# A change to a kernel

A Trainium2 kernel in raw Bass. Each change is traced through the code before it is run; then its result is given, and at the end why.

## The inputs

From the reference program:

~~~python
D_MODEL = 1024
BATCH = 1
SEQ = 256
DEPTH = 2
GRID_W = 64
CTX_LEN = 256
D_FF = ((8 * D_MODEL // 3 + 255) // 256) * 256
HALF_STEP = 0.5
N_MOD = 9
RMS_EPS = 1e-6
NEG_INF = -1e30
CONV_CH = D_MODEL // 4
CONV_K = 3
POOL_CH = D_MODEL // 4
POOL_WINDOWS = (2, 4, 8, 16)
POOL_GROUP = POOL_CH // 4
NA_HEAD_DIM = 64
NA_CH = D_MODEL // 2
NA_HEADS = NA_CH // NA_HEAD_DIM
NA_KH_MAX = 8
NA_KW = 16
NA_QC = 16
NA_KB = NA_QC + NA_KW - 1
D_MIX = CONV_CH + POOL_CH + NA_CH
OFF_B = CONV_CH
OFF_C = 2 * CONV_CH
OFF_P = 3 * CONV_CH
OFF_Q = 3 * CONV_CH + POOL_CH
OFF_K = OFF_Q + NA_CH
OFF_V = OFF_K + NA_CH
D_IN = OFF_V + NA_CH
DEPTH_2 = 1
D_MIX_2 = D_MODEL
RET_HEADS = 4
RET_DK = 128
RET_DV = 128
RET_CHUNK = 128
NSA_HEADS = 8
NSA_KV_GROUPS = 2
NSA_HPG = NSA_HEADS // NSA_KV_GROUPS
NSA_DH = 64
CMP_LEN = 32
CMP_STRIDE = 16
CMP_HID = 256
SEL_BLOCK = 64
SEL_TOPN = 16
WINDOW = 512
Q_BLOCK = 128
FORCED_SCORE = 1e9
ROPE_THETA = 10000.0
PEER_HEADS = 8
PEER_NKEYS = 128
def setup_inputs(seed=0):
    out = dict(first_inputs(seed))
    for name, value in second_inputs(seed + 1).items():
        if name != "x":
            out[name + "_2"] = value
    return out
def setup_inputs(seed=0):
    import zlib
    import numpy as np
    out = dict(_drawn_inputs(seed))
    spreads = {}
    factors = {'b_mod': 3.187,
     'norm_g': 4.059,
     'rpb': 8.0,
     'b_ada_2': 3.094,
     'g_norm_mix_2': 7.786,
     'pe_cmp_k_2': 8.0,
     'pe_cmp_v_2': 7.004,
     'w_cmp_k1_2': 3.443,
     'b_cmp_k1_2': 8.0,
     'w_cmp_k2_2': 3.182,
     'b_cmp_v1_2': 41.377,
     'g_norm_ffn_2': 6.626,
     'g_norm_final_2': 7.736}
    for name, (base, spread) in spreads.items():
        noise = np.random.default_rng([zlib.crc32(name.encode()), seed]).standard_normal(out[name].shape)
        drawn = base * np.exp(spread * noise) if base else spread * noise
        out[name] = __import__('jax').numpy.asarray(drawn.astype(out[name].dtype))
    for name, factor in factors.items():
        out[name] = (out[name] * factor).astype(out[name].dtype)
    return out
~~~

## The kernel

This version passes the check below. Parts that the changes do not touch are left out, as marked.

~~~python
from contextlib import ExitStack
import numpy as np
import concourse.bass as bass
from concourse import mybir
F32 = mybir.dt.float32
F32R = mybir.dt.float32r
U32 = mybir.dt.uint32
ALU = mybir.AluOpType
ACT = mybir.ActivationFunctionType
AX = mybir.AxisListType.X
P = 128
D = 1024
KT = D // P
S = 256
T2 = 2 * S
LAYERS = 2
D_FF = 2816
# ... lines 18 to 23 stand in the diff
TINY = float(np.finfo(np.float32).tiny)
NS = 4
UNIT = KT * P
# ... lines 27 to 29 left out
FFN_UNITS = 2 * FT + KT * len(HIDDEN)
FIRST_UNITS = 2 * KT // 2
# ... lines 32 to 42 left out
PH, TOPK, NK = 8, 16, 128
# ... lines 44 to 46 left out
    at = 0
# ... lines 48 to 57 left out
    at = 0
# ... lines 59 to 66 left out
        self.sem, self.base = sem, base
    def at(self, n):
        return n + self.base
class Signal:
    def __init__(self, ctx, nc, name):
        self.sem = ctx.enter_context(nc.semaphore(name))
        self.base = 0
    def at(self, n):
        return n + self.base
    def passed(self, n):
        self.base += n
    def take(self, n):
        span = Span(self.sem, self.base)
        self.base += n
        return span
class Stream:
# ... lines 83 to 85 left out
        self.hi = ctx.enter_context(nc.sbuf_tensor("weight_hi", [P, 2, UNIT], F32R))
        self.lo = ctx.enter_context(nc.sbuf_tensor("weight_lo", [P, 2, UNIT], F32R))
# ... lines 88 to 93 left out
    def take(self, n):
        view = Units(self, self.g0)
        self.g0 += n
        return view
    def used_at(self, k):
        return 2 * k + 2 * (self.g0 + 1)
    def round(self, act, c, j, halves=(0, 1)):
        g = self.g0 + j
        for i in halves:
# ... lines 103 to 108 left out
            nc.scalar.activation(self.hi[:, g % 2, h], self.ring[:, g % NS, h], ACT.Copy).then_inc(self.rounded, 1)
# ... lines 110 to 130 left out
    def load(self, eng, lo, hi):
        hi = min(hi, self.total)
        first = 0
        for src, n in self.segments:
            a, b = max(lo, first), min(hi, first + n)
            if a < b:
# ... lines 137 to 143 left out
                for g in range(a + NS * cycles, b):
                    if g >= NS:
                        eng.wait_ge(self.split, 2 * (g - NS + 1))
                    eng.dma_start(self.ring[:, g % NS, :], src[g - first]).then_inc(self.loaded[g % NS], 16)
# ... lines 148 to 150 left out
class Units(Stream):
    def __init__(self, stream, g0):
        self.nc, self.segments, self.total, self.g0 = stream.nc, stream.segments, stream.total, g0
        self.ring, self.hi, self.lo = stream.ring, stream.hi, stream.lo
        self.loaded, self.rounded, self.split, self.used = stream.loaded, stream.rounded, stream.split, stream.used
    def pair(self, pe, outs, x, ready):
        nc = self.nc
        for kt in range(KT):
            i = kt // (KT // 2)
            if kt % (KT // 2) == 0:
                w = [self.half(pe, 0, j, i) for j in range(2)]
            pe.wait_ge(ready.sem, ready.at(kt + 1))
            b = slice(kt * P - i * HALF, (kt + 1) * P - i * HALF)
            for j in range(2):
                last = product(nc, outs[j], [((w[j][0][:, b], w[j][1][:, b]), x(kt))], start=(kt == 0), stop=(kt == KT - 1))
                if j == 0 and kt % (KT // 2) == KT // 2 - 1:
                    last.then_inc(self.used, 1)
        last.then_inc(self.used, 2)
# ... lines 169 to 172 left out
        last = nc.tensor.matmul(out, a_lo, b_hi, start=False, stop=stop and n == len(pairs) - 1)
    return last
def split_activations(nc, hi, lo, x):
    first = nc.vector.tensor_copy(hi, x)
# ... lines 177 to 182 left out
class Chip:
    def __init__(self, ctx, nc, dram):
        def sb(name, shape, dt=F32):
            return ctx.enter_context(nc.sbuf_tensor(name, shape, dt))
        def sig(name):
            return Signal(ctx, nc, name)
        self.nc, self.dram, self.extra = nc, dram, {}
        self.bank = [ctx.enter_context(nc.psum_tensor(f"bank{b}", [P, 512], F32)) for b in range(8)]
        self.x2 = sb("x2", [P, KT, S])
        self.cols = sb("cols", [P, N_COLS])
        self.silu_c = sb("silu_c", [P, KT, 2])
        self.silu_c2 = sb("silu_c2", [P, KT])
        self.mod_sums = sb("mod_sums", [P, MOD_UNITS, 4])
        self.mods = [sb(f"mod{l}", [P, N_MOD * KT, 2]) for l in range(LAYERS)]
        self.gains = [sb(f"gain{l}", [P, 3, KT, 2]) for l in range(LAYERS)]
        self.half_gates = [sb(f"half_gate{l}", [P, 2, KT, 2]) for l in range(LAYERS)]
        self.mod2 = sb("mod2", [P, 6 * KT])
        self.gain2 = sb("gain2", [P, 2, KT])
# ... lines 201 to 207 stand in the diff
        self.warm, self.norms = sb("warm", [P, 8]), 0
        self.evicted, self.biased, self.x2_there = sig("evicted"), sig("biased"), sig("x2_there")
        self.scaled, self.h_ready = sig("scaled"), sig("h_ready")
        self.dve_step, self.act_step, self.pool_step = sig("dve_step"), sig("act_step"), sig("pool_step")
        self.table, self.loaded_x, self.constants = sig("table"), sig("loaded_x"), sig("constants")
        self.product, self.copied, self.added = sig("product"), sig("copied"), sig("added")
        self.silu_done, self.gated = sig("silu_done"), sig("gated")
        self.mod_loaded = [sig("mod_loaded0"), sig("mod_loaded1")]
        self.hot0, self.hot1, self.spread, self.kept = sig("hot0"), sig("hot1"), sig("spread"), sig("kept")
        self.columns_there = sig("columns_there")
# ... lines 218 to 223 stand in the diff
        self.gates = sb("gates", [P, 2, 24])
        self.nmax4, self.rsum4 = sb("nmax4", [P, 4, 2]), sb("rsum4", [P, 4, 2])
        self.iota = sb("iota", [P, P])
        self.split_in = sig("split_in")
        self.ffn_step = sig("ffn_step")
        self.gelu_done = sig("gelu_done")
        self.scored, self.scores_read, self.maxed = sig("scored"), sig("scores_read"), sig("maxed")
        self.exped, self.probs, self.turned = sig("exped"), sig("probs"), sig("turned")
        self.moved, self.mixed = sig("moved"), sig("mixed")
    def col(self, name, at=0, n=None):
        lo, size = COLS[name]
        return self.cols[:, lo + at:lo + (size if n is None else at + n)]
    def take(self, ctx, width, words):
        sb = lambda name, shape, dt: ctx.enter_context(self.nc.sbuf_tensor(f"{name}_{width}", shape, dt))
        self.hi, self.lo = sb("operand_hi", [P, KT, width], F32R), sb("operand_lo", [P, KT, width], F32R)
        self.arena, self.words = sb("arena", [P, words], F32), words
    def take_more(self, ctx, name, words=0, **more):
        sb = lambda n, shape, dt: ctx.enter_context(self.nc.sbuf_tensor(f"{n}_{name}", shape, dt))
        if words:
            self.extension = sb("extension", [P, words], F32)
        for buffer, (shape, dt) in more.items():
            self.extra[buffer] = sb(buffer, shape, dt)
    def part(self, at, *shape):
        n = int(np.prod(shape))
        if at < self.words:
            assert at + n <= self.words
            flat = self.arena[:, at:at + n]
        else:
            flat = self.extension[:, at - self.words:at - self.words + n]
        if len(shape) == 1:
            return flat
        if len(shape) == 2:
            return flat.rearrange("p (a b) -> p a b", b=shape[1])
        return flat.rearrange("p (a b c) -> p a b c", b=shape[1], c=shape[2])
A_X, A_H, A_RSTD = 0, 4096, 8192
# ... lines 259 to 271 left out
def in_order(eng, signal, instruction):
    signal.passed(1)
    instruction.then_inc(signal.sem, 1)
    eng.wait_ge(signal.sem, signal.base)
class OldNorm:
    def __init__(self, chip, x, h, root, rstd, gain, shift, groups, width, split=True):
        self.chip, self.x, self.h, self.root, self.rstd = chip, x, h, root, rstd
        self.gain, self.shift, self.groups, self.t = gain, shift, groups, width
# ... lines 280 to 283 left out
    def scalar_root(self, act):
# ... lines 285 to 287 left out
        act.wait_ge(c.summed.sem, c.summed.at(1))
# ... lines 289 to 299 left out
    def tensor(self, pe):
# ... lines 301 to 305 left out
        last.then_inc(c.summed.sem, 1)
# ... lines 307 to 327 left out
    def parts(self, dve, kt):
        c, nc, t = self.chip, self.chip.nc, self.t
        dve.wait_ge(c.h_ready.sem, c.h_ready.at(kt + 1))
        first, rest = split_activations(nc, c.hi[:, kt, 0:t], c.lo[:, kt, 0:t], self.h[:, kt, 0:t])
# ... lines 332 to 342 left out
class Norm:
    def __init__(self, chip, x, h, gain, shift, groups, after=None, first=0, by_sums=False):
        self.chip, self.x, self.h, self.gain, self.shift = chip, x, h, gain, shift
        self.groups, self.width, self.after, self.first, self.by_sums = groups, groups[-1][1], after, first, by_sums
        self.hi, self.lo = chip.hi, chip.lo
        self.warm_at = chip.norms
        chip.norms += 1
        self.squared, self.gathered, self.summed = chip.squared.take(KT), chip.gathered.take(0 if by_sums else 1), chip.summed.take(1)
        self.rooted, self.inverted, self.rstd_there = chip.rooted.take(1), chip.inverted.take(1), chip.rstd_there.take(1)
        self.scaled, self.h_ready, self.split_in = chip.scaled.take(KT), chip.h_ready.take(KT), chip.split_in.take(KT)
        self.blocks = self.width // P
    def warm(self, act):
        at = self.warm_at
        self.chip.nc.scalar.activation(self.chip.warm[:, at:at + 1], self.chip.eps[:, 0:1], ACT.Sqrt)
    def square(self, act, kt):
        nc, t = self.chip.nc, self.width
        if self.after:
            act.wait_ge(self.after.sem, self.after.at(self.first + kt + 1))
# ... lines 361 to 370 left out
    def sums(self, pe):
# ... lines 372 to 381 left out
        last.then_inc(self.summed.sem, 1)
    def root(self, act):
        c, nc, n = self.chip, self.chip.nc, self.blocks
        act.wait_ge(self.summed.sem, self.summed.at(1))
# ... lines 386 to 402 left out
        for g, (lo, hi) in enumerate(self.groups):
# ... lines 404 to 416 left out
        for g, (lo, hi) in enumerate(self.groups):
# ... lines 418 to 426 left out
class DoubleNorm(Norm):
# ... lines 428 to 430 left out
        self.final_gain, self.blocks = final_gain, 2 * S // P
        self.ratio = chip.ratio.take(1)
        self.x2_there = chip.x2_there.take(KT)
    def square(self, act, kt):
        nc = self.chip.nc
        act.wait_ge(self.after.sem, self.after.at(self.first + kt + 1))
# ... lines 437 to 439 left out
    def means(self, dve):
        c, nc = self.chip, self.chip.nc
        dve.wait_ge(self.summed.sem, self.summed.at(1))
# ... lines 443 to 458 left out
        nc.vector.scalar_tensor_tensor(c.x2[:, kt, :], self.x[:, kt, 0:S], self.final_gain(kt), c.bank[7][:, 0:S],
                                       ALU.mult, ALU.mult).then_inc(self.x2_there.sem, 1)
# ... lines 461 to 467 stand in the diff
        self.sums = chip.part(A_GATE, 2, 256)
        self.table, self.loaded_x, self.silued = chip.table.take(16), chip.loaded_x.take(16), chip.silued.take(1)
        self.first_summed, self.copied, self.turned = chip.first_summed.take(self.n), chip.copied.take(self.n), chip.turned.take(self.n)
    def sync(self, sp):
        chip, d = self.chip, self.chip.dram
# ... lines 473 to 476 left out
    def gpsimd(self, pool):
        chip, nc, d = self.chip, self.chip.nc, self.chip.dram
# ... lines 479 to 485 stand in the diff
            out=chip.ident[:, :], in_=chip.ident[:, :], compare_op=ALU.not_equal, fill=1.0, base=0,
            pattern=[[-1, P]], channel_multiplier=1).then_inc(chip.constants.sem, 1)
# ... lines 488 to 491 left out
    def tensor(self, pe):
        chip, nc = self.chip, self.chip.nc
        def turn(l):
            pe.wait_ge(self.copied.sem, self.copied.at(l + 1))
            for b in range(2):
                last = nc.tensor.transpose(chip.bank[2][:, 4 * l + 2 * b:4 * l + 2 * b + 2],
                                           self.sums[0:2, l % 2, b * P:(b + 1) * P], chip.ident[0:2, 0:2])
            last.then_inc(self.turned.sem, 1)
# ... lines 500 to 515 left out
    def scalar(self, act):
        chip, nc = self.chip, self.chip.nc
# ... lines 518 to 526 left out
        for l in range(self.n):
            act.wait_ge(self.first_summed.sem, self.first_summed.at(l + 1))
            if l >= 2:
                act.wait_ge(self.turned.sem, self.turned.at(l - 1))
# ... lines 531 to 534 left out
    def vector(self, dve):
        chip, nc = self.chip, self.chip.nc
        dve.wait_ge(self.loaded_x.sem, self.loaded_x.at(16))
        self.norm.invert(dve)
        dve.wait_ge(self.turned.sem, self.turned.at(self.n))
        for b in range(2):
            dst = chip.mod_sums[:, 0:self.n, :].rearrange("p u (g b) -> p u g b", b=2)[:, :, :, b]
            src = chip.bank[2][:, 0:4 * self.n].rearrange("p (u b g) -> p u b g", b=2, g=2)[:, :, b, :]
# ... lines 543 to 547 left out
class Modulation:
    def __init__(self, chip, first, n, groups, early=0):
        self.chip, self.first, self.n, self.groups, self.early = chip, first, n // 2, groups, early
        self.steps = KT * groups
        self.blocks = 4 * groups
        self.w = chip.part(A_MOD, 2, 2 * MOD_UNIT).rearrange("p s (u k n) -> p s u k n", u=2, k=KT)
        self.acc = chip.part(A_ACC, 2, 2, 512)
# ... lines 555 to 560 stand in the diff
            src = self.chip.dram["w_mods"][2 * (2 * i + j) + (self.first + u)].rearrange("p (k n) -> p k n", k=KT)
            pool.dma_start(self.w[:, j, u, :, :], src).then_inc(self.loaded[j].sem, 16)
    def begin(self, pool):
        for j in range(2):
            self.load(pool, 0, j)
    def gpsimd(self, pool):
        c, nc = self.chip, self.chip.nc
        def take(i, j):
            d = 2 * i + j
            pool.wait_ge(self.rounded.sem, self.rounded.at(d + 1))
            if d:
                pool.wait_ge(self.summed.sem, self.summed.at(d))
            n = 512 * self.groups
            nc.gpsimd.tensor_tensor(self.lo[:, 0:n], self.flat(j), self.hi[:, 0:n].bitcast(F32), ALU.subtract)\
                .then_inc(self.halved.sem, 1)
# ... lines 576 to 585 left out
    def accumulate(self, dve, d, quarter):
# ... lines 587 to 592 left out
        for kt in (2 * quarter, 2 * quarter + 1):
            for g in range(self.groups):
# ... lines 595 to 599 left out
                else:
                    dve.wait_ge(self.stepped.sem, self.stepped.at(self.steps * d + ((kt - 1) * self.groups + g + 1)))
                    ins = nc.vector.scalar_tensor_tensor(acc, w, scale, acc, ALU.mult, ALU.add)
                ins.then_inc(self.stepped.sem, 1)
    def round(self, act, d):
        c, nc = self.chip, self.chip.nc
        act.wait_ge(self.stepped.sem, self.stepped.at(self.steps * (d + 1)))
        if d:
            act.wait_ge(self.summed.sem, self.summed.at(d))
        nc.scalar.activation(self.hi[:, 0:512 * self.groups], self.flat(d % 2), ACT.Copy).then_inc(self.rounded.sem, 1)
# ... lines 610 to 631 stand in the diff
    mod, gain, half_gate = chip.mods[layer], chip.gains[layer], chip.half_gates[layer]
    u0 = layer * LAYER_UNITS
    for b in range(2):
        src = chip.mod_sums[:, u0 + lo * KT // 2:u0 + hi * KT // 2, :].rearrange("p u (g b) -> p u g b", b=2)[:, :, :, b]
        bias = chip.col("b_mod", layer * N_MOD * KT + lo * KT + b, (hi - lo) * KT - b)[:, ::2]
        last = nc.vector.tensor_tensor(mod[:, lo * KT + b:hi * KT:2, :], src,
                                       bias.unsqueeze(2).to_broadcast([P, (hi - lo) * KT // 2, 2]), ALU.add)
    in_order(dve, chip.dve_step, last)
# ... lines 640 to 648 left out
def finish_mod2(chip, dve):
    nc = chip.nc
    src = chip.mod_sums[:, LAYERS * LAYER_UNITS:MOD_UNITS, 0:2]
# ... lines 652 to 657 left out
def norm1(chip, layer, i, width, after=None, first=0, by_sums=False):
    groups = [(0, S), (S, T2)][:width // S]
# ... lines 660 to 664 left out
    part = ([P, max(HIDDEN), T2], F32R)
    mod = ([P, 1024], F32R)
    chip.take_more(ctx, name, A_FFN, hidden_hi=part, hidden_lo=part, mod_hi=mod, mod_lo=mod)
class Ffn:
    def __init__(self, chip, stream, layer, which, norm, work=None, finish=None, gate_first=False, mixed_in=None):
        self.chip, self.layer, self.which, self.norm, self.t = chip, layer, which, norm, norm.width
        self.work, self.finish, self.gate_first, self.mixed_in = work, finish, gate_first, mixed_in
        self.x = chip.part(A_X, KT, T2)
        self.hi, self.lo = chip.hi, chip.lo
        self.hid_hi, self.hid_lo = chip.extra["hidden_hi"], chip.extra["hidden_lo"]
        self.gate_buf = chip.part(A_GATE, 2, T2)
        self.units = stream.take(FFN_UNITS)
# ... lines 677 to 695 left out
    def tensor(self, pe):
        chip, units, work, t = self.chip, self.units, self.work, self.t
# ... lines 698 to 702 left out
        for n0, nh, u0, r0, d0, more in self.parts:
            for u in range(2 * nh):
                n, half = n0 + u // 2, u % 2
# ... lines 706 to 708 left out
                    units.chunk(pe, 0, u0 + u, chip.bank[2 * (u // 2 % 2) + half][:, 0:t],
                                lambda kt: (self.hi[:, kt, 0:t], self.lo[:, kt, 0:t]))
# ... lines 711 to 716 stand in the diff
                    pe.wait_ge(self.added.sem, self.added.at(r - 1))
                d = d0 + nh // 2 + n // 4
                final = work and d == work.n
                if final and n == KT - 1:
                    work.sum(pe, d - 1)
                units.chunk(pe, 0, u0 + 2 * nh + n, chip.bank[4 + n % 2][:, 0:t],
                            lambda kt: (self.hid_hi[:, kt, 0:t], self.hid_lo[:, kt, 0:t]), n=nh,
# ... lines 724 to 729 stand in the diff
            self.norm.root(act)
        self.norm.round(act)
        for n0, nh, u0, r0, d0, more in self.parts:
            for u in range(2 * nh):
# ... lines 734 to 738 left out
                        .then_inc(self.silu_done.sem, 1)
                units.round(act, 0, u0 + u + 2, [1])
# ... lines 741 to 751 stand in the diff
                if work and n % 4 == 1 and n // 4 < more and not final:
                    work.round(act, d - 1)
                if final and n == KT // 2:
                    work.round(act, d - 1)
        self.then.square(act, KT - 1)
    def vector(self, dve):
        chip, nc, units, work, t = self.chip, self.chip.nc, self.units, self.work, self.t
# ... lines 759 to 761 left out
        for n0, nh, u0, r0, d0, more in self.parts:
            for u in range(2 * nh):
# ... lines 764 to 766 left out
                if u % 2:
# ... lines 768 to 772 left out
                    first, rest = split_activations(nc, hi, lo, g)
                    first.then_inc(self.ffn_step.sem, 1)
                    dve.wait_ge(self.ffn_step.sem, self.ffn_step.at(2 * n + 2))
                    rest().then_inc(self.gated.sem, 1)
                    units.subtract(dve, 0, u0 + u + 2, [1])
                if work:
                    work.accumulate(dve, d0 + u // NS, j)
# ... lines 780 to 792 stand in the diff
                                                          chip.half_gates[self.layer][:, self.which, n, g:g + 1], self.x[:, n, lo:hi],
                                                          ALU.mult, ALU.add)
                last.then_inc(self.added.sem, 1)
# ... lines 796 to 801 stand in the diff
        self.hi, self.lo = chip.hi, chip.lo
        self.u, self.v = chip.part(A_U, 16, T2), chip.part(A_V, 4, 512)
        self.bias = chip.part(A_BIAS, NA_H * BIAS_ROWS * GRID)
        self.width = [S if last and n < CH_K else T2 for n in range(16)]
        self.units = stream.take(20)
        self.table, self.evicted, self.biased = chip.table.take(48), chip.evicted.take(20), chip.biased.take(1)
    def sync(self, sp):
        chip, d = self.chip, self.chip.dram
        ffn = self.ffn
        sp.wait_ge(ffn.added.sem, ffn.added.at(3 * KT))
        sp.wait_ge(ffn.work.summed.sem, ffn.work.summed.at(ffn.work.n))
        sp.dma_start(self.bias, d["rel_bias"][self.layer]).then_inc(self.table.sem, 16)
        sp.dma_start(chip.extra["pool_w"][:, :, :], d["pool_w"][self.layer]).then_inc(self.table.sem, 16)
        sp.dma_start(chip.extra["pool_inv"][:, :, :], d["pool_inv"]).then_inc(self.table.sem, 16)
        self.units.load_ahead(sp, 20)
    def gpsimd(self, pool):
        chip, nc = self.chip, self.chip.nc
# ... lines 819 to 834 left out
        chip, nc, units, hi, lo = self.chip, self.chip.nc, self.units, self.hi, self.lo
# ... lines 836 to 854 left out
    def scalar(self, act):
        chip, nc, units = self.chip, self.chip.nc, self.units
# ... lines 857 to 867 left out
        for tt in range(4):
            nc.scalar.activation(self.v[:, tt, :], chip.bank[4 + tt][:, :], ACT.Copy).then_inc(self.evicted.sem, 1)
# ... lines 870 to 874 left out
class Mix:
    def __init__(self, chip, layer, last, mix_in):
        self.chip, self.layer, self.mix_in = chip, layer, mix_in
# ... lines 878 to 888 left out
        self.scored, self.scores_read, self.maxed, self.exped, self.probs, self.turned, self.copied = (
            s.take(n) for s in (chip.scored, chip.scores_read, chip.maxed, chip.exped, chip.probs, chip.turned, chip.copied))
        self.product, self.moved, self.mixed = chip.product.take(n // 2 + 1), chip.moved.take(n // 2), chip.mixed.take(1)
# ... lines 892 to 896 left out
    def gpsimd(self, pool):
        chip, nc, layer, u, y, ng, t = self.chip, self.chip.nc, self.layer, self.u, self.y, self.ng, self.t
# ... lines 899 to 914 left out
        for b in range(2):
# ... lines 916 to 919 left out
            src, dst = a, c
            for n in range(2 + 2 * b):
                gap, at = 1 << n, (2 << n) - 1
                step(eng.tensor_tensor(dst[:, :, at:wide], src[:, :, at:wide], src[:, :, at - gap:wide - gap], ALU.add))
                src, dst = dst, src
# ... lines 925 to 931 left out
    def tensor(self, pe):
        chip, nc, items, keys = self.chip, self.chip.nc, self.items, self.keys
# ... lines 934 to 944 left out
        def transposes(w):
# ... lines 946 to 952 left out
            mm.then_inc(self.turned.sem, 1)
        def values(n):
# ... lines 955 to 957 left out
            if n >= 2:
                pe.wait_ge(self.moved.sem, self.moved.at(n - 1))
# ... lines 960 to 978 left out
            mm = nc.tensor.matmul(chip.bank[6 + b][:, 0:t], chip.extra["pool_w"][:, b, :], y[:, 2 + b, 0:t],
                                  start=True, stop=True)
        mm.then_inc(self.product.sem, 1)
    def scalar(self, act):
        chip, nc, items, keys = self.chip, self.chip.nc, self.items, self.keys
# ... lines 984 to 990 left out
        def copies(w):
# ... lines 992 to 994 left out
            act.wait_ge(self.turned.sem, self.turned.at(w + 1))
# ... lines 996 to 1000 left out
        def move(n):
            g, h, _ = items[2 * n]
            po = 64 * (h % 2)
            act.wait_ge(self.product.sem, self.product.at(n + 1))
            nc.scalar.activation(y[po:po + 64, 4 + h // 2, g * S:(g + 1) * S], chip.bank[4 + n % 2][po:po + 64, 0:S],
                                 ACT.Copy).then_inc(self.moved.sem, 1)
# ... lines 1007 to 1019 left out
    def vector(self, dve):
        chip, nc, items, keys = self.chip, self.chip.nc, self.items, self.keys
        sc, bias = self.sc, self.bias
        def scale(w):
# ... lines 1024 to 1027 left out
            if w >= 4:
                dve.wait_ge(self.turned.sem, self.turned.at(w - 3))
# ... lines 1030 to 1054 left out
class AddProduct:
    def __init__(self, chip, stream, x, y, gate, groups, mix=None):
        self.chip, self.x, self.y, self.gate, self.groups, self.mix = chip, x, y, gate, groups, mix
        self.hi, self.lo, self.t = chip.hi, chip.lo, groups[-1][1]
        self.units = stream.take(KT)
# ... lines 1060 to 1066 left out
        chip, units, t = self.chip, self.units, self.t
# ... lines 1068 to 1073 left out
    def scalar(self, act):
        nc, units, t = self.chip.nc, self.units, self.t
        if self.mix:
            act.wait_ge(self.mix.y_there.sem, self.mix.y_there.at(2))
        for kt in range(KT):
            nc.scalar.activation(self.hi[:, kt, 0:t], self.y[:, kt, 0:t], ACT.Copy).then_inc(self.copied.sem, 1)
# ... lines 1080 to 1086 left out
        chip, nc, units, t = self.chip, self.chip.nc, self.units, self.t
# ... lines 1088 to 1121 left out
class Proj:
    def __init__(self, chip, stream, norm):
        self.chip, self.norm = chip, norm
        norm.hi, norm.lo = self.hi, self.lo = chip.hi, chip.lo
# ... lines 1126 to 1130 left out
        self.units = stream.take(28)
# ... lines 1132 to 1144 left out
        chip, nc, units, hi, lo = self.chip, self.chip.nc, self.units, self.hi, self.lo
# ... lines 1146 to 1164 left out
    def scalar(self, act):
        chip, nc, units, u = self.chip, self.chip.nc, self.units, self.u
        self.norm.root(act)
        self.norm.round(act)
        for k in range(N_PROJ // 2):
# ... lines 1170 to 1172 left out
            if k == 0:
                nc.scalar.activation(u[:, 0, :], chip.bank[0][:, 0:S], ACT.Copy)
                nc.scalar.activation(u[:, 1, :], chip.bank[6][:, 0:S], ACT.Copy).then_inc(self.evicted.sem, 1)
# ... lines 1176 to 1195 left out
    at, n = TAB[name]
    return chip.part(B_TAB + at, *(shape or (n,)))
def stage_rope(chip):
    nc, u = chip.nc, chip.part(B_U, N_PROJ, S)
    pairs = [(n, min(n + 2, ROPE_ALL)) for n in range(0, ROPE_ALL, 2)]
    with nc.Block() as block:
        @block.tensor
        def _(pe):
            for k, (lo, hi) in enumerate(pairs):
# ... lines 1205 to 1207 left out
                mm.then_inc(chip.turned.sem, 1)
        @block.vector
        def _(dve):
            for k, (lo, hi) in enumerate(pairs):
# ... lines 1212 to 1216 left out
                dve.wait_ge(chip.turned.sem, chip.turned.at(k + 1))
# ... lines 1218 to 1221 left out
def stage_retention(chip):
# ... lines 1223 to 1228 left out
    with nc.Block() as block:
        @block.tensor
        def _(pe):
# ... lines 1232 to 1247 left out
            for n, part in enumerate(halves):
                nc.tensor.matmul(chip.bank[4 + n][:, :], chip.ones[:, :], ry[:, part], start=True, stop=True)\
                    .then_inc(chip.summed.sem, 1)
            pe.wait_ge(chip.squared.sem, chip.squared.at(1))
            for n, part in enumerate(halves):
                nc.tensor.matmul(chip.bank[6 + n][:, :], chip.ones[:, :], t1[:, part], start=True, stop=True)\
                    .then_inc(chip.summed.sem, 1)
        @block.scalar
        def _(act):
            nc.scalar.activation(u[:, R_G:R_G + RET_H, :], u[:, R_G:R_G + RET_H, :], ACT.Silu).then_inc(chip.silu_done.sem, 1)
            for n, part in enumerate(halves):
                act.wait_ge(chip.product.sem, chip.product.at(2 * n + 2))
                nc.scalar.activation(ry[:, part], chip.bank[2 + n][:, :], ACT.Copy).then_inc(chip.copied.sem, 1)
            act.wait_ge(chip.scaled.sem, chip.scaled.at(1))
            nc.scalar.activation(t1, ry, ACT.Square).then_inc(chip.squared.sem, 1)
            for n, part in enumerate(halves):
                act.wait_ge(chip.summed.sem, chip.summed.at(3 + n))
# ... lines 1265 to 1267 left out
        def _(dve):
# ... lines 1269 to 1276 left out
            dve.wait_ge(chip.summed.sem, chip.summed.at(2))
# ... lines 1278 to 1286 left out
    for sig, n in ((chip.scored, 4), (chip.probs, 4), (chip.product, 4), (chip.copied, 2), (chip.summed, 4),
                   (chip.squared, 1), (chip.rooted, 1), (chip.scaled, 1), (chip.silu_done, 1)):
        sig.passed(n)
def stage_compress(chip):
# ... lines 1291 to 1302 left out
    with nc.Block() as block:
        @block.vector
        def _(dve):
            for n, chunk in enumerate((N_KC, N_VC)):
                for g in range(2):
                    src = u[64 * g:64 * g + 64, chunk, :]
# ... lines 1309 to 1343 left out
        def _(pe):
# ... lines 1345 to 1373 left out
            mm.then_inc(chip.turned.sem, 1)
        @block.scalar
        def _(act):
# ... lines 1377 to 1383 left out
            nc.scalar.activation(vc[0:NCB, :, :].rearrange("p a b -> p (a b)"), chip.bank[5][0:NCB, 0:P], ACT.Copy).then_inc(chip.copied.sem, 1)
            act.wait_ge(chip.maxed.sem, chip.maxed.at(1))
            nc.scalar.activation(sc, sc, ACT.Exp).then_inc(chip.exped.sem, 1)
            act.wait_ge(chip.turned.sem, chip.turned.at(1))
            for b in range(4):
                nc.scalar.activation(ptc[0:NCB, 2 * b:2 * b + 2, :].rearrange("p a b -> p (a b)"), chip.bank[b][0:NCB, :], ACT.Copy)
    for sig, n in ((chip.gated, 1), (chip.scored, 1), (chip.maxed, 1), (chip.exped, 1), (chip.probs, 1), (chip.product, 5),
                   (chip.silu_done, 4), (chip.copied, 1), (chip.turned, 1)):
        sig.passed(n)
def stage_sparse(chip):
# ... lines 1394 to 1398 left out
    with nc.Block() as block:
        @block.tensor
        def _(pe):
# ... lines 1402 to 1410 left out
            def transposes(w):
# ... lines 1412 to 1419 left out
                mm.then_inc(chip.turned.sem, 1)
            def values(hh):
                g = hh % 2
                pe.wait_ge(chip.copied.sem, chip.copied.at(2 * hh + 2))
                if hh >= 2:
                    pe.wait_ge(chip.moved.sem, chip.moved.at(hh - 1))
# ... lines 1426 to 1441 left out
        def _(act):
# ... lines 1443 to 1450 left out
            def copies(w):
                hh, qt = items[w]
                act.wait_ge(chip.turned.sem, chip.turned.at(w + 1))
                if hh >= 2:
                    act.wait_ge(chip.product.sem, chip.product.at(hh - 1))
                src = chip.bank[2 + w % 2][:, :].rearrange("p (b k) -> p b k", b=2)
                nc.scalar.activation(pts[:, hh % 2, :, P * qt:P * qt + P * (qt + 1)], src[:, :, 0:P * (qt + 1)], ACT.Copy)\
                    .then_inc(chip.copied.sem, 1)
            def move(hh):
                po = 64 * (hh % 2)
                act.wait_ge(chip.product.sem, chip.product.at(hh + 1))
                nc.scalar.activation(y[po:po + 64, 4 + hh // 2, :], chip.bank[4 + hh % 2][po:po + 64, 0:S], ACT.Copy)\
                    .then_inc(chip.moved.sem, 1)
# ... lines 1464 to 1473 left out
        def _(dve):
            def scale(w):
# ... lines 1476 to 1479 left out
                if w >= 4:
                    dve.wait_ge(chip.turned.sem, chip.turned.at(w - 3))
# ... lines 1482 to 1501 left out
    for sig in (chip.scored, chip.scores_read, chip.maxed, chip.exped, chip.probs, chip.turned, chip.copied):
# ... lines 1503 to 1505 left out
class Scores:
    def __init__(self, chip, stream, norm):
        self.chip, self.norm = chip, norm
        self.hi, self.lo = chip.hi, chip.lo
        self.keys = chip.part(E_KEYS, 16 * NK)
        self.q, self.s = chip.part(E_Q, 16, S), chip.part(E_SC, 2, 16, NK)
        self.units = stream.take(16)
# ... lines 1513 to 1519 left out
        chip, nc, units, q, keys = self.chip, self.chip.nc, self.units, self.q, self.keys
# ... lines 1521 to 1536 left out
    def scalar(self, act):
# ... lines 1538 to 1540 left out
        for k in range(8):
# ... lines 1542 to 1544 left out
            if k == 0:
                nc.scalar.activation(q[:, 0, :], chip.bank[0][:, 0:S], ACT.Copy)
                nc.scalar.activation(q[:, 1, :], chip.bank[6][:, 0:S], ACT.Copy).then_inc(self.evicted.sem, 1)
# ... lines 1548 to 1568 left out
def stage_retrieve(chip):
# ... lines 1570 to 1587 left out
    with nc.Block() as block:
# ... lines 1589 to 1600 left out
        def _(dve):
            step = lambda ins: in_order(dve, chip.dve_step, ins)
            def first(c, j, both=False):
# ... lines 1604 to 1612 left out
            def best(values, index, source, spare, lo=0, hi=0):
                both = list(zip(values, index, source, spare))
                at = [lo + (hi - lo) * n // 4 for n in range(5)]
                for half in range(2):
                    k = slice(8 * half, 8 * half + 8)
                    src = [x[3] if half else x[2] for x in both]
# ... lines 1619 to 1632 left out
            for tt in range(2):
                groups = 8 + PH // 2
                if tt:
                    dve.wait_ge(chip.columns_there.sem, chip.columns_there.at(1))
                upto = lambda n: P * n // groups if tt else 0
# ... lines 1638 to 1677 left out
        def _(act):
            def keep(c, j):
                if j % 2:
                    act.wait_ge(chip.spread.sem, chip.spread.at(HOTS * c + (j + 1)))
                    nc.scalar.activation(weight[:, bass.ds(HOTS * c + (j - 1), 2), :].rearrange("p a b -> p (a b)"),
                                         chip.bank[4 + j // 2][:, 0:2 * P], ACT.Copy).then_inc(chip.kept.sem, 1)
            for tt in range(2):
                act.wait_ge(chip.maxed.sem, chip.maxed.at(tt + 1))
                nc.scalar.activation(slots[:, 2, :], slots[:, 2, :], ACT.Exp).then_inc(chip.exped.sem, 1)
                act.wait_ge(chip.turned.sem, chip.turned.at(tt + 1))
# ... lines 1688 to 1692 left out
        def _(pe):
# ... lines 1694 to 1703 left out
            for tt in range(2):
# ... lines 1705 to 1707 left out
                mm.then_inc(chip.turned.sem, 1)
# ... lines 1709 to 1716 left out
def stage_experts(chip, stream):
# ... lines 1718 to 1721 left out
    with nc.Block() as block:
# ... lines 1723 to 1766 left out
        def _(dve):
            def weigh(k, at):
# ... lines 1769 to 1771 left out
                first, rest = split_activations(nc, g_hi[:, at, :], g_lo[:, at, :], f[:, at, :])
                first.then_inc(chip.ffn_step.sem, 1)
# ... lines 1774 to 1789 left out
def stage_finish(chip, out):
# ... lines 1791 to 1794 left out
    with nc.Block() as block:
# ... lines 1796 to 1801 left out
        def _(pe):
            pe.wait_ge(chip.copied.sem, chip.copied.at(4))
            for kt in range(KT):
# ... lines 1805 to 1807 left out
                mm.then_inc(chip.turned.sem, 1)
        @block.vector
        def _(dve):
            for kt in range(KT):
                dve.wait_ge(chip.turned.sem, chip.turned.at(2 * (kt // 2) + 2))
# ... lines 1813 to 1847 left out
def build(nc, dram, out):
    with ExitStack() as ctx:
# ... lines 1850 to 1852 left out
            segments += [(dram["ffn"][l][0], FFN_UNITS), (dram["w_mix"][l], 28), (dram["ffn"][l][1], FFN_UNITS)]
        segments += [(dram["w_second"], 28 + KT + 16), (dram["experts"], 2 * NK)]
        stream = Stream(ctx, nc, segments)
# ... lines 1856 to 1862 stand in the diff
                width = S if last else T2
                groups = [(0, S)] if last else [(0, S), (S, T2)]
                with ExitStack() as sublayer:
                    take_for_ffn(chip, sublayer, f"ffn{l}0")
                    if l == 0:
                        norm = norm1(chip, 0, 0, T2, by_sums=True)
                        stages.append(Start(chip, stream, norm))
                        work = Modulation(chip, FIRST_UNITS, 32, 2, early=KT // 4)
# ... lines 1871 to 1884 left out
                with ExitStack() as sublayer:
                    take_for_ffn(chip, sublayer, f"ffn{l}1")
                    add.then = norm1(chip, l, 2, width, add.added)
                    work = Modulation(chip, 40, 32, 2) if l == 0 else None
# ... lines 1889 to 1908 left out
def _layout(inp):
    def blocks(w):
        n = w.shape[1]
        return w.reshape(KT, P, n // P, P).transpose(2, 1, 0, 3).reshape(n // P, P, UNIT)
    def rows(w):
# ... lines 1914 to 1923 left out
    for l in range(LAYERS):
        for k in range(2):
            a_b = blocks(inp["ffn_w_in"][l, k])
            w2 = inp["ffn_w_out"][l, k].reshape(FT, P, KT, P)
            n0 = 0
# ... lines 1929 to 2009 left out
def kernel(**inputs):
# ... lines 2011 to 2014 left out
    dram = {k: nc.dram_tensor(f"in_{k}", v.shape, mybir.dt.from_np(v.dtype), kind="ExternalInput").ap()
# ... lines 2016 to 2020 left out
~~~

## The check

Each version is built for the chip and then run in the instruction-level simulator with its race detector on. The run must end, and the outputs must be finite and agree with the reference within bounds. A version can fail by a data race, a semaphore race, a deadlock, NaN or inf, wrong values, a read of memory that it has not written, or a refusal by the build. The simulator fills memory that was never written with NaN and refuses most reads of bytes that still belong to an earlier tile. The race detector takes semaphore waits and drains, with what follows from them, as order. Queue order serves between TensorE's matmuls and transposes, except in the row-tile case below; on another engine it does not order a compute instruction's write after an earlier compute instruction's read, whatever the distance. It also counts as data races, when nothing orders them, two engines on one PSUM bank and 32-partition quadrant, reads included; two matmuls from different row tiles of one tiling mode into one bank and quadrant; and two Pool instructions in which different Q7 cores both read or both write the same 16 partitions, the cores being counted from each operand's start partition. A wait on an engine's compute instruction covers its earlier compute instructions. Most reads of SBUF or PSUM bytes last written under another tensor's name are refused, padding included.

## Change 1, to the kernel above

~~~diff
--- before.py
+++ after.py
@@ -18,6 +18,7 @@
 FT = D_FF // P
 N_MOD = 9
 LAYER_UNITS = N_MOD * KT // 2
+ROWS = 32
 MOD_UNITS = LAYERS * LAYER_UNITS + 6 * KT // 2
 EPS = 1e-6
 NEG = -1e30
@@ -201,7 +202,6 @@
         self.ident = sb("ident", [P, P])
         self.ones = sb("ones", [P, P])
         self.eps = sb("eps", [P, 1])
-        self.ones_r = sb("ones_r", [P, 2], F32R)
         self.squared, self.summed, self.rooted = sig("squared"), sig("summed"), sig("rooted")
         self.gathered, self.inverted, self.rstd_there = sig("gathered"), sig("inverted"), sig("rstd_there")
         self.silued, self.first_summed, self.y_there, self.ratio = sig("silued"), sig("first_summed"), sig("y_there"), sig("ratio")
@@ -218,6 +218,7 @@
         self.mod_first = [sig(f"mod_first{n}") for n in range(4)]
         self.mod_step, self.mod_summed = sig("mod_step"), sig("mod_summed")
         self.mod_rounded, self.mod_split = sig("mod_rounded"), sig("mod_split")
+        self.mod_moved, self.mod_turned = sig("mod_moved"), sig("mod_turned")
         self.root4, self.rstd4 = sb("root4", [P, 4]), sb("rstd4", [P, 4])
         self.gain_both = sb("gain_both", [P, KT])
         self.nmax, self.rsum = sb("nmax", [P, 4]), sb("rsum", [P, 4])
@@ -461,7 +462,7 @@
 class Start:
     def __init__(self, chip, stream, norm):
         self.chip, self.norm = chip, norm
-        self.stream, self.units = stream, Units(stream, 0)
+        self.stream, self.units, self.pick = stream, Units(stream, 0), chip.extra["pick"]
         self.n, self.slots = FIRST_UNITS, 4
         self.x = chip.part(A_X, KT, T2)
         self.w = [chip.part(A_MOD + MOD_UNIT * i, MOD_UNIT) for i in range(self.slots)]
@@ -479,7 +480,8 @@
         for l in range(self.slots):
             pool.dma_start(self.w[l], d["w_mods"][l]).then_inc(chip.mod_first[l].sem, 16)
         nc.gpsimd.memset(chip.ones[:, :], 1.0)
-        nc.gpsimd.memset(chip.ones_r[:, :].bitcast(F32), 1.0)
+        in_order(pool, chip.pool_step, nc.gpsimd.memset(self.pick[:, :].bitcast(F32), 0.0))
+        nc.gpsimd.memset(self.pick[:, ROWS - 1:ROWS].bitcast(F32), 1.0)
         nc.gpsimd.memset(chip.eps[:, :], EPS)
         in_order(pool, chip.pool_step, nc.gpsimd.memset(chip.ident[:, :], 0.0))
         nc.gpsimd.affine_select(
@@ -555,6 +557,8 @@
         self.hi, self.lo = chip.extra["mod_hi"], chip.extra["mod_lo"]
         self.loaded = [s.take(32 * (self.n // 2)) for s in chip.mod_loaded]
         self.stepped = chip.mod_step.take(self.steps * self.n)
+        self.pick, self.rows = chip.extra["pick"], chip.part(A_RSTD, 512)[0:ROWS]
+        self.moved, self.turned = (s.take(1 + (early > 0)) for s in (chip.mod_moved, chip.mod_turned))
         self.rounded, self.halved, self.summed = (s.take(self.n) for s in (chip.mod_rounded, chip.mod_split, chip.mod_summed))
     def load(self, pool, i, j):
         for u in range(2):
@@ -610,22 +614,33 @@
     def sum(self, pe, d):
         c, nc = self.chip, self.chip.nc
         pe.wait_ge(self.halved.sem, self.halved.at(d + 1))
-        for n in range(self.blocks):
-            at = 2 * self.blocks * d + 2 * n
-            out = c.bank[6 + (d < self.early)][:, at:at + 2]
-            b = slice(n * P, (n + 1) * P)
-            nc.tensor.matmul(out, self.hi[:, b], c.ones_r[:, :], start=True, stop=False)
-            last = nc.tensor.matmul(out, self.lo[:, b], c.ones_r[:, :], start=False, stop=True)
+        for g in range(self.groups):
+            row = self.groups * d + g
+            pick = self.pick[:, ROWS - 1 - row:2 * ROWS - 1 - row]
+            out = c.bank[6 + (d < self.early)][0:ROWS, :]
+            final = d in (self.early - 1, self.n - 1) and g == self.groups - 1
+            nc.tensor.matmul(out, pick, self.hi[:, g * 512:(g + 1) * 512], start=(d in (0, self.early) and g == 0), stop=False)
+            last = nc.tensor.matmul(out, pick, self.lo[:, g * 512:(g + 1) * 512], start=False, stop=final)
         last.then_inc(self.summed.sem, 1)
+    def move(self, act, upto):
+        c, nc = self.chip, self.chip.nc
+        act.wait_ge(self.summed.sem, self.summed.at(upto))
+        nc.scalar.activation(self.rows[:, :], c.bank[6 + (upto == self.early)][0:ROWS, :], ACT.Copy).then_inc(self.moved.sem, 1)
+    def turn(self, pe, upto):
+        c, nc = self.chip, self.chip.nc
+        pe.wait_ge(self.moved.sem, self.moved.at(1 if upto == self.early or not self.early else 2))
+        for k in range(4):
+            last = nc.tensor.transpose(c.bank[6 + (upto == self.early)][:, k * ROWS:(k + 1) * ROWS],
+                                       self.rows[:, k * P:(k + 1) * P], c.ident[0:ROWS, 0:ROWS])
+        last.then_inc(self.turned.sem, 1)
     def collect(self, dve, lo, hi):
         c, nc = self.chip, self.chip.nc
-        dve.wait_ge(self.summed.sem, self.summed.at(hi))
+        dve.wait_ge(self.turned.sem, self.turned.at(1 if hi == self.early or not self.early else 2))
         for g in range(self.groups):
-            src = c.bank[6 + (lo < self.early)][:, 2 * self.blocks * lo:2 * self.blocks * hi].rearrange("p (d g u b x) -> p d g u b x",
-                                                                                    g=self.groups, u=2, b=2, x=2)[:, :, g, :, :, 0]
+            src = c.bank[6 + (hi == self.early)][:, 0:4 * ROWS].rearrange("p (u b d g) -> p g d u b", u=2, b=2, g=self.groups)
             dst = c.mod_sums[:, self.first + 2 * lo:self.first + 2 * hi, 2 * g:2 * g + 2]\
                 .rearrange("p (d u) b -> p d u b", u=2)
-            last = nc.vector.tensor_copy(dst, src)
+            last = nc.vector.tensor_copy(dst, src[:, g, lo:hi])
         in_order(dve, c.dve_step, last)
 def finish_mod(chip, dve, layer, lo, hi):
     nc = chip.nc
@@ -711,6 +726,8 @@
                 d = d0 + u // NS
                 if work and u % NS == 3 and d:
                     work.sum(pe, d - 1)
+            if self.gate_first and n0 == 0:
+                work.turn(pe, work.early)
             for n in range(KT):
                 r = r0 + n
                 if r >= 2:
@@ -724,6 +741,8 @@
                             ready=None if n else self.gated, before=n0)
                 if work and n % 4 == 3 and n // 4 < more and not final:
                     work.sum(pe, d - 1)
+        if work:
+            work.turn(pe, work.n)
     def scalar(self, act):
         chip, nc, units, work, t = self.chip, self.chip.nc, self.units, self.work, self.t
         if not self.norm.by_sums:
@@ -741,11 +760,15 @@
                 d = d0 + u // NS
                 if work and j == 1 and d:
                     work.round(act, d - 1)
+                if self.gate_first and u == 13:
+                    work.move(act, work.early)
             if n0 + nh == FT:
                 self.then.warm(act)
             for n in range(KT):
                 if n0 + nh == FT and n:
                     self.then.square(act, n - 1)
+                if work and n0 + nh == FT and n == KT - 1:
+                    work.move(act, work.n)
                 units.round(act, 0, u0 + 2 * nh + n + 2)
                 d = d0 + nh // 2 + n // 4
                 final = work and d == work.n
@@ -780,13 +803,10 @@
                 if u % 2 == 0:
                     units.subtract(dve, 0, u0 + u + 2, [1])
             if self.gate_first and n0 == 0:
-                work.collect(dve, 0, KT // 4)
+                work.collect(dve, 0, work.early)
                 finish_mod(chip, dve, 0, 2, 3)
             for n in range(KT):
                 units.subtract(dve, 0, u0 + 2 * nh + n + 2, [0])
-                if work and n0 + nh == FT and n == KT - 1:
-                    work.collect(dve, KT // 4 if self.gate_first else 0, work.n)
-                    self.finish(dve)
                 dve.wait_ge(units.used, units.used_at(u0 + 2 * nh + n))
                 for g, (lo, hi) in enumerate(self.norm.groups):
                     last = nc.vector.scalar_tensor_tensor(self.x[:, n, lo:hi], chip.bank[4 + n % 2][:, lo:hi],
@@ -796,6 +816,9 @@
                 units.subtract(dve, 0, u0 + 2 * nh + n + 2, [1])
                 if n // 4 < more:
                     work.accumulate(dve, d0 + nh // 2 + n // 4, n % 4)
+        if work:
+            work.collect(dve, KT // 4 if self.gate_first else 0, work.n)
+            self.finish(dve)
 class MixIn:
     def __init__(self, chip, stream, layer, last, norm, ffn):
         self.chip, self.layer, self.last, self.norm, self.ffn = chip, layer, last, norm, ffn
@@ -1856,7 +1879,8 @@
         stages = []
         with ExitStack() as first:
             chip.take(first, T2, A_WORDS)
-            chip.take_more(first, "pooling", pool_w=([P, 2, P], F32), pool_inv=([P, 2, S], F32))
+            chip.take_more(first, "pooling", pool_w=([P, 2, P], F32), pool_inv=([P, 2, S], F32),
+                           pick=([P, 2 * ROWS - 1], F32R))
             x, h = chip.part(A_X, KT, T2), chip.part(A_H, KT, T2)
             for l in range(LAYERS):
                 last = l == LAYERS - 1
~~~

### Trace

1. The diff in order.
- `ROWS = 32` is added.
- `ones_r` is dropped.
- Signals `mod_moved` and `mod_turned` are added.
- `Start` takes `extra["pick"]`, `[P, 63]` F32R. Pool memsets it to 0, then sets column 31 to 1.
- `Modulation` gains `rows` (arena at `A_RSTD`, 32 partitions by 512), `moved` and `turned`.
- `sum` now accumulates rows into bank 6 or 7. `move` copies the bank to `rows` on ScalarE, `turn` transposes back on TensorE, and `collect` reads 128 columns.
- `Ffn.tensor` gets `turn(early)` and `turn(n)`.
- `Ffn.scalar` gets `move(early)` at `u == 13` and `move(n)` in the last part.
- `Ffn.vector` moves the last `collect` and `finish` behind all parts.
- `build` allocates `pick`.

2. `pick`. Row r uses columns `31-r : 63-r`, so its one sits at local column r. Row 0 uses 31:63, row 15 uses 16:48 and row 31 uses 0:32, all inside 63. The zero memset passes through `in_order`, so the one lands after it. The later Pool `affine_select` increments `constants` and covers both. Bitcast memsets write under the same tensor name. This closes.

3. `sum`. For `n = 32 // 2 = 16` and `groups = 2`, row = 2d + g runs 0..31.
- With `early = 2`, d = 0,1 use bank 7 and d = 2..15 use bank 6. `start` is true at d = 0,g = 0 and at d = 2,g = 0.
- The output is `[32, 512]` fp32, one full bank. Unpicked rows gain exact zeros.
- Could a start clear bits of an open group? The Trainium skill's PSUM page says `first_mm` clears the whole bank over the written quadrants. Only the first matmul of each bank's group carries it, and the printed FFN chunks use banks 0..5.
- With `early = 0`, `d in (0, 0)` starts once, in bank 6. This closes.

4. `turn` and `collect`. Four fp32 transposes of `[32, 128]` give `[128, 32]` at columns 32k. The old block order was (g u b), so k = 2u + b and the column inside is 2d + g. The pattern `(u b d g)` over 128 columns agrees: strides are 64, 32, 2 and 1. `src[:, g, lo:hi]` selects d = 0..1 early and 2..15 later, and the destination has matching d, u, b sizes. With one group the pattern leaves 32 d values, of which n are taken. VectorE has one PSUM input, so the operand is legal.

5. First part, early move.
- TensorE runs `sum(pe, 0)` at u = 7 and `sum(pe, 1)` at u = 11.
- ScalarE rounds d = 1 at u = 9 (`j == 1`), before its wait at u = 13 on `summed.at(2)`. So that wait can be met.
- `move` makes `moved` base+1, `turn(early)` waits base+1 and `collect` waits `turned` base+1. The chain closes within the first part if it reaches u = 13.

6. Does the ScalarE line run only once? It is `if self.gate_first and u == 13: work.move(act, work.early)`, inside `for n0, nh, ... in self.parts`. The other engines' early steps say `self.gate_first and n0 == 0`; this one has no `n0` test. It therefore runs in every part with 2nh > 13, that is nh >= 7.

7. The part sizes. The line defining `HIDDEN` is left out, but printed lines bound it.
- `added.at(3 * KT)` gives three parts, and they sum to FT = 2816/128 = 22.
- Steps are `d0 + u // NS`, followed by `d0 + nh // 2 + n // 4`, which fits whole groups of four u only for even nh.
- The steps total 11 plus the `more` values; 16 is met with 2, 2 and 1.
- Even triples whose first part reaches u = 13, as `turn(early)` needs, include (8, 8, 6), (8, 6, 8) and (10, 6, 6). Only a triple whose later parts are all at most 6 escapes a repeat. The balanced split has a second part of 8, where u runs 0..15 and passes 13.

8. Values with (8, 8, 6). `moved` takes 2.
- First part, u = 13: base+1.
- Second part, u = 13: the wait on `summed.at(2)` is long satisfied, bank 7 is copied again and `moved` becomes base+2.
- Third part: u ends at 11, so no repeat.
- Last part, n = 7: ScalarE waits `summed.at(16)`, copies bank 6 to `rows` and makes base+3.
- TensorE `turn(pe, 16)` waits only for `moved.at(2)`, which the second part already met.

9. Does another wait order `turn(n)` after `move(n)`? At n = 7 TensorE issues `sum(pe, 15)`, then chunk 7, then `turn`. ScalarE's rounds for chunk 7 are issued at its n = 5 (`u0 + 2 * nh + n + 2`), before its n = 7 `move`. So chunk 7 does not cover that copy. The `added.at(r - 1)` wait covers VectorE adds before it, also earlier. Nothing printed orders ScalarE's write of `rows` before TensorE's read, nor ScalarE's read of bank 6 before TensorE's transpose into columns 0..127 of partitions 0..31. The PSUM page requires two engines on one bank and quadrant to be kept apart by a semaphore.

10. The repeated early copy itself. It overwrites `rows` after `turn(early)`. ScalarE in the second part waits on second-part products, which TensorE issues behind that turn, and VectorE's early `collect` precedes the gated work those chunks need. The copy itself is ordered; its harm is the extra increment.

11. Late `collect`. VectorE's final `collect` waits `turned` base+2 and `finish` follows. The early gate `finish_mod(chip, dve, 0, 2, 3)` still precedes the adds that use it. ScalarE's last `move` waits for `sum(15)`, whose rounding came at n = 4, so no cycle appears. Whether later norms touch `A_RSTD` or bank 6 is left open, since many of their lines are omitted.

12. Weighing. The arithmetic of rows, transposes and `collect` is consistent. The main fault is the unguarded `u == 13`, which under the likely part sizes lets the final transpose wait pass early. Data could still be right by timing, yet the accesses to `rows` and bank 6 would be unordered. The unseen `HIDDEN` leaves (10, 6, 6) as an escape. The forecast is a data race at the final `turn`.

Verdict before the run: it fails with a data race (chance of passing: 40 in 100).

### Result

The version failed with a data race.

~~~text
PsumBankConflict: PSUM bank conflict (core 0): Activation READ(bank6) and the earlier PE WRITE(bank6) both use PSUM bank 6, partitions 0-31, and nothing orders them: the earlier instruction is PE instruction #1770 and engine Activation is only synchronized with PE instructions through #1750.
Prior Instruction I-3142 :  PE Matmult out=[dt.float32@bank6_set+32:[[512, 128], [1, 32]]] in=[dt.float32@ident_set:[[128, 32], [1, 32]], dt.float32@arena_512_set+8320:[[9216, 32], [1, 128]]] start_tensor_calc=True stop_tensor_calc=True is_transpose=True tile_size=(32, 128) tile_position=(0, 0) 
Current Instruction I-11892 : ACT Activation wait:S[mod_summed]>=16 out=[dt.float32@arena_512_set+8192:[[9216, 32], [1, 512]]] in=[dt.float32@bank6_set:[[512, 32], [1, 512]], 0, 1, 0] func=ActivationFunctionType.Copy  update:S[mod_moved]++1
~~~

## Trying a fix

Steps 6, 8 and 9 hold. The Activation read waiting for `mod_summed>=16` is `move(n)`; the earlier PE write at `bank6+32` is the second transpose of `turn(n)`. A repeated `u == 13` copy likely raised `mod_moved` early, so PE #1770 did not wait for that read.

~~~diff
--- before.py
+++ after.py
@@ -761,5 +761,5 @@
                 if work and j == 1 and d:
                     work.round(act, d - 1)
-                if self.gate_first and u == 13:
+                if self.gate_first and n0 == 0 and u == 13:
                     work.move(act, work.early)
             if n0 + nh == FT:
~~~

With the `n0 == 0` test the early copy runs once, so the second `mod_moved` increment comes only from `move(n)` and `turn(n)` waits for it. The count then matches the two taken. The remaining risk is the late `collect`: it now follows the last `added`, so the next norm's sums, in a left-out part, could write bank 6 unordered. That keeps the odds moderate. Chance of passing: 66 in 100.

The patched version passed the check.

The pass confirms that one early copy and one final copy match the two increments taken, so the patch cures the fault; it was not run on a chip. Nothing of the change is given up, and the printed lines show no other place to mend. The "likely" of the cause rested on the left-out `HIDDEN`. The forecast's risk at the late `collect` rested on left-out norm lines; the check reported nothing there.

## Why change 1 failed

The deciding rule is the one from the Trainium skill's PSUM page: two engines on one bank and quadrant need a semaphore between them. Before the change, `collect` waited on `summed` and VectorE read the sums straight from the bank, with no ScalarE copy and no transpose back into it. A chip is exposed too: by that page a collision raises an error and gives wrong data, and the early transpose can turn stale rows.

The trace in hindsight. The forecast was right, by the right cause. Steps 6, 8 and 9 decided it, and they hold.

Step 7 rested on the left-out `HIDDEN`; the result settles that a later part reaches u = 13. The gap from #1750 to #1770 is 20, which fits 6 × 3 matmuls plus two transposes, so a last part of 6 is likely.

Step 10's claim that the repeated copy itself is ordered leans on left-out ScalarE waits, and step 11 leaves later users open. The pass finds no simulator fault at those later users, but it does not test step 10, since the patched version makes no repeated copy; it settles nothing about a chip.

To carry over. When a one-time handoff is placed inside a loop over parts, count how often each engine's side runs; an extra increment lets the next wait on that same semaphore pass before its real producer.
